# Peeling one head out of the projection and recurrence loops on the four compute engines, with the zero-valued semaphore waits guarded

A Trainium2 kernel in raw Bass, reviewed for correctness before it was run.

## The reference

~~~python
import jax, jax.numpy as jnp
from jax import lax
import numpy as np
D_MODEL = 1024
BATCH = 1
SEQ = 1024
DEPTH = 2
DEC_BATCH = 8
DEC_SEQ = 1
PAST_LEN = 4096
PAGE_SIZE = 128
N_A_LAYERS = DEPTH // 2
N_B_LAYERS = DEPTH - N_A_LAYERS
HG_HEAD_K = 128
HG_HEADS = D_MODEL // HG_HEAD_K
HG_HEAD_V = D_MODEL // HG_HEADS
HG_KEY_DIM = HG_HEADS * HG_HEAD_K
HG_VAL_DIM = HG_HEADS * HG_HEAD_V
HG_CHUNK = 64
ATT_HEAD_DIM = 64
ATT_Q_HEADS = D_MODEL // ATT_HEAD_DIM
ATT_KV_HEADS = max(1, ATT_Q_HEADS // 8)
ATT_GROUP = ATT_Q_HEADS // ATT_KV_HEADS
ATT_Q_DIM = ATT_Q_HEADS * ATT_HEAD_DIM
WINDOW = 128
ATT_BLOCK = WINDOW
ROPE_THETA = 500000.0
ROT_DIM = ATT_HEAD_DIM // 4
NORM_EPS = 1e-6
MASK_VALUE = -1e30
kernel_name = 'yoco_hgrn2_swa_sink_decode_step'
F32 = jnp.float32
def _rmsnorm(x, g):
    xf = x.astype(F32)
    r = lax.rsqrt(jnp.mean(xf * xf, axis=-1, keepdims=True) + NORM_EPS)
    return (xf * r * g.astype(F32)).astype(x.dtype)
def _rope(x, pos):
    half = ROT_DIM // 2
    inv_freq = 1.0 / (ROPE_THETA ** (jnp.arange(half, dtype=F32) * 2.0 / ROT_DIM))
    ang = pos.astype(F32)[:, None] * inv_freq[None, :]
    cos = jnp.cos(ang)[None, :, None, :]
    sin = jnp.sin(ang)[None, :, None, :]
    xf = x.astype(F32)
    x1, x2, rest = xf[..., :half], xf[..., half:ROT_DIM], xf[..., ROT_DIM:]
    out = jnp.concatenate([x1 * cos - x2 * sin, x2 * cos + x1 * sin, rest], axis=-1)
    return out.astype(x.dtype)
def _chunked_gated_recurrence(q, k, v, log_f, s0):
    B, T, H, _ = q.shape
    dv = v.shape[-1]
    C = min(HG_CHUNK, T)
    pad = (-T) % C
    n = (T + pad) // C
    def blocks(a):
        a = jnp.pad(a, ((0, 0), (0, pad), (0, 0), (0, 0)))
        return a.reshape(B, n, C, H, a.shape[-1]).transpose(1, 0, 3, 2, 4)
    causal = jnp.tril(jnp.ones((C, C), dtype=bool))[:, :, None]
    def step(S, inp):
        qc, kc, vc, lc = inp
        b = jnp.cumsum(lc, axis=2)
        o = jnp.einsum('bhtd,bhde->bhte', qc * jnp.exp(b), S)
        diff = b[:, :, :, None, :] - b[:, :, None, :, :]
        decay = jnp.where(causal, jnp.exp(jnp.where(causal, diff, 0.0)), 0.0)
        a = jnp.einsum('bhtd,bhsd,bhtsd->bhts', qc, kc, decay)
        o = o + jnp.einsum('bhts,bhse->bhte', a, vc)
        b_end = b[:, :, -1:, :]
        S = (jnp.exp(b_end[:, :, 0, :])[..., None] * S
             + jnp.einsum('bhsd,bhse->bhde', kc * jnp.exp(b_end - b), vc))
        return S, o
    s_fin, o = lax.scan(step, s0, (blocks(q), blocks(k), blocks(v), blocks(log_f)))
    o = o.transpose(1, 0, 3, 2, 4).reshape(B, n * C, H, dv)[:, :T]
    return o, s_fin
def _hgrn2_layer(h, s0, norm_g, w_in, lb, gnorm, w_out):
    B, T, _ = h.shape
    u = _rmsnorm(h, norm_g) @ w_in
    q, f, i, g = jnp.split(u, [HG_KEY_DIM, 2 * HG_KEY_DIM, 2 * HG_KEY_DIM + HG_VAL_DIM], axis=-1)
    q = jax.nn.silu(q.astype(F32)).reshape(B, T, HG_HEADS, HG_HEAD_K)
    f = f.astype(F32).reshape(B, T, HG_HEADS, HG_HEAD_K)
    lb = lb.astype(F32).reshape(HG_HEADS, HG_HEAD_K)
    log_f = jax.nn.log_sigmoid(f) + jnp.log1p(lb * jnp.exp(-f))
    k = (1.0 - lb) * jax.nn.sigmoid(-f)
    v = i.astype(F32).reshape(B, T, HG_HEADS, HG_HEAD_V)
    o, s_new = _chunked_gated_recurrence(q, k, v, log_f, s0.astype(F32))
    o = _rmsnorm(o, gnorm).reshape(B, T, HG_VAL_DIM)
    y = (o * jax.nn.silu(g.astype(F32))).astype(h.dtype) @ w_out
    return h + y, s_new.astype(s0.dtype)
def _shared_kv(h, kv_norm, w_kv, pos):
    B, T, _ = h.shape
    u = _rmsnorm(h, kv_norm) @ w_kv
    k, v = jnp.split(u, 2, axis=-1)
    k = _rope(k.reshape(B, T, ATT_KV_HEADS, ATT_HEAD_DIM), pos)
    v = v.reshape(B, T, ATT_KV_HEADS, ATT_HEAD_DIM)
    return k, v
def _sink_attention(q, k, v, mask, sinks):
    scale = ATT_HEAD_DIM ** -0.5
    s = jnp.einsum('bnqkgd,bnskd->bnkgqs', q.astype(F32), k.astype(F32)) * scale
    valid = mask[None, :, None, None]
    s = jnp.where(valid, s, MASK_VALUE)
    sink = sinks.astype(F32)[None, None, :, :, None, None]
    m = jnp.maximum(jnp.max(s, axis=-1, keepdims=True), sink)
    p = jnp.where(valid, jnp.exp(s - m), 0.0)
    denom = jnp.sum(p, axis=-1, keepdims=True) + jnp.exp(sink - m)
    return jnp.einsum('bnkgqs,bnskd->bnqkgd', p / denom, v.astype(F32))
def _swa_layer(h, k, v, pos, past_k, past_v, norm_g, w_in, sinks, w_out):
    B, T, _ = h.shape
    u = _rmsnorm(h, norm_g) @ w_in
    q, gate = jnp.split(u, [ATT_Q_DIM], axis=-1)
    q = _rope(q.reshape(B, T, ATT_Q_HEADS, ATT_HEAD_DIM), pos)
    q = q.reshape(B, T, ATT_KV_HEADS, ATT_GROUP, ATT_HEAD_DIM)
    sinks_g = sinks.reshape(ATT_KV_HEADS, ATT_GROUP)
    if past_k is None:
        nb = T // ATT_BLOCK
        qb = q.reshape(B, nb, ATT_BLOCK, ATT_KV_HEADS, ATT_GROUP, ATT_HEAD_DIM)
        def band(a):
            ab = a.reshape(B, nb, ATT_BLOCK, ATT_KV_HEADS, ATT_HEAD_DIM)
            prev = jnp.concatenate([jnp.zeros_like(ab[:, :1]), ab[:, :-1]], axis=1)
            return jnp.concatenate([prev, ab], axis=2)
        tq = jnp.arange(ATT_BLOCK)[:, None]
        j = jnp.arange(2 * ATT_BLOCK)[None, :]
        rel = tq + ATT_BLOCK - j
        mask = ((rel >= 0) & (rel <= WINDOW))[None]
        mask = mask & ((jnp.arange(nb)[:, None, None] > 0) | (j[None] >= ATT_BLOCK))
        o = _sink_attention(qb, band(k), band(v), mask, sinks_g)
    else:
        w = past_k.shape[1]
        kk = jnp.concatenate([past_k.astype(k.dtype), k], axis=1)[:, None]
        vv = jnp.concatenate([past_v.astype(v.dtype), v], axis=1)[:, None]
        kpos = jnp.concatenate([pos[0] - w + jnp.arange(w, dtype=pos.dtype), pos])
        rel = pos[:, None] - kpos[None, :]
        mask = ((rel >= 0) & (rel <= WINDOW))[None]
        o = _sink_attention(q[:, None], kk, vv, mask, sinks_g)
    o = o.reshape(B, T, ATT_Q_DIM)
    y = (o * jax.nn.silu(gate.astype(F32))).astype(h.dtype) @ w_out
    return h + y
def _trunk(x, pos, s0, past_k, past_v, a_norm, a_w_in, a_lb_logits, a_gnorm, a_w_out,
           kv_norm, w_kv, b_norm, b_w_in, b_sinks, b_w_out, final_norm):
    p = jax.nn.softmax(a_lb_logits.astype(F32), axis=0)
    lbs = jnp.cumsum(p, axis=0) - p[0:1]
    h = x
    new_states = []
    k = v = None
    for layer in range(DEPTH):
        if layer < N_A_LAYERS:
            h, s = _hgrn2_layer(h, s0[layer], a_norm[layer], a_w_in[layer], lbs[layer],
                                a_gnorm[layer], a_w_out[layer])
            new_states.append(s)
        else:
            if layer == N_A_LAYERS:
                k, v = _shared_kv(h, kv_norm, w_kv, pos)
            j = layer - N_A_LAYERS
            h = _swa_layer(h, k, v, pos, past_k, past_v, b_norm[j], b_w_in[j], b_sinks[j], b_w_out[j])
    return _rmsnorm(h, final_norm), jnp.stack(new_states), k, v
def setup_inputs(seed: int = 0) -> dict:
    key = jax.random.key(seed)
    ks = jax.random.split(key, 20)
    D = D_MODEL
    w_rows = min(WINDOW, PAST_LEN)
    a_in = 2 * HG_KEY_DIM + 2 * HG_VAL_DIM
    b_in = 2 * ATT_Q_DIM
    kv_out = 2 * ATT_KV_HEADS * ATT_HEAD_DIM
    nrm = jax.random.normal
    return {
        'x_prompt': nrm(ks[0], (BATCH, SEQ, D), F32),
        'x_sample': nrm(ks[1], (DEC_BATCH, DEC_SEQ, D), F32),
        'state_hgrn': 0.5 * nrm(ks[2], (N_A_LAYERS, DEC_BATCH, HG_HEADS, HG_HEAD_K, HG_HEAD_V), F32),
        'cache_k_win': nrm(ks[3], (DEC_BATCH, w_rows, ATT_KV_HEADS, ATT_HEAD_DIM), F32),
        'cache_v_win': nrm(ks[4], (DEC_BATCH, w_rows, ATT_KV_HEADS, ATT_HEAD_DIM), F32),
        'a_norm': 1.0 + 0.05 * nrm(ks[5], (N_A_LAYERS, D), F32),
        'a_w_in': nrm(ks[6], (N_A_LAYERS, D, a_in), F32) * D ** -0.5,
        'a_lb_logits': nrm(ks[7], (N_A_LAYERS, HG_KEY_DIM), F32),
        'a_gnorm': 1.0 + 0.05 * nrm(ks[8], (N_A_LAYERS, HG_HEAD_V), F32),
        'a_w_out': nrm(ks[9], (N_A_LAYERS, HG_VAL_DIM, D), F32) * HG_VAL_DIM ** -0.5,
        'kv_norm': 1.0 + 0.05 * nrm(ks[10], (D,), F32),
        'w_kv': nrm(ks[11], (D, kv_out), F32) * D ** -0.5,
        'b_norm': 1.0 + 0.05 * nrm(ks[12], (N_B_LAYERS, D), F32),
        'b_w_in': nrm(ks[13], (N_B_LAYERS, D, b_in), F32) * D ** -0.5,
        'b_sinks': nrm(ks[14], (N_B_LAYERS, ATT_Q_HEADS), F32),
        'b_w_out': nrm(ks[15], (N_B_LAYERS, ATT_Q_DIM, D), F32) * ATT_Q_DIM ** -0.5,
        'final_norm': 1.0 + 0.05 * nrm(ks[16], (D,), F32),
    }
def reference(x_prompt, x_sample, state_hgrn, cache_k_win, cache_v_win, a_norm, a_w_in,
              a_lb_logits, a_gnorm, a_w_out, kv_norm, w_kv, b_norm, b_w_in, b_sinks,
              b_w_out, final_norm):
    bp, tp, _ = x_prompt.shape
    ts = x_sample.shape[1]
    s0_prompt = jnp.zeros((N_A_LAYERS, bp, HG_HEADS, HG_HEAD_K, HG_HEAD_V), x_prompt.dtype)
    pos_p = jnp.arange(tp, dtype=jnp.int32)
    pos_s = PAST_LEN + jnp.arange(ts, dtype=jnp.int32)
    y_prompt, st_p, k_p, v_p = _trunk(x_prompt, pos_p, s0_prompt, None, None,
                                      a_norm, a_w_in, a_lb_logits, a_gnorm, a_w_out,
                                      kv_norm, w_kv, b_norm, b_w_in, b_sinks, b_w_out, final_norm)
    y_sample, st_s, k_s, v_s = _trunk(x_sample, pos_s, state_hgrn, cache_k_win, cache_v_win,
                                      a_norm, a_w_in, a_lb_logits, a_gnorm, a_w_out,
                                      kv_norm, w_kv, b_norm, b_w_in, b_sinks, b_w_out, final_norm)
    w_keep = min(WINDOW, tp)
    return (y_prompt, y_sample, st_p, st_s, k_p[:, -w_keep:], v_p[:, -w_keep:], k_s, v_s)
_drawn_inputs = setup_inputs
def setup_inputs(seed=0):
    import zlib
    import numpy as np
    out = dict(_drawn_inputs(seed))
    spreads = {}
    factors = {'b_norm': 8.0, 'b_sinks': 8.0}
    for name, (base, spread) in spreads.items():
        noise = np.random.default_rng([zlib.crc32(name.encode()), seed]).standard_normal(out[name].shape)
        drawn = base * np.exp(spread * noise) if base else spread * noise
        out[name] = __import__('jax').numpy.asarray(drawn.astype(out[name].dtype))
    for name, factor in factors.items():
        out[name] = (out[name] * factor).astype(out[name].dtype)
    return out
~~~

## The kernel before

This version passed the check below.

Parts that the change does not touch are left out, as marked.

~~~python
from contextlib import ExitStack
from types import SimpleNamespace
import concourse.bass as bass
from concourse import mybir
D = 1024
P = 128
KT = D // P
SEQ, DEC = 1024, 8
T = SEQ + DEC
NU = 3
TU = T // NU
HEADS = 8
NC = SEQ // P
LEVELS = (64, 32, 16, 8, 4, 2, 1)
NL = len(LEVELS)
HP = 8
EPS = 1e-6
MASKED = -1e30
N_G = 3 * HEADS
N_AO = N_G + HEADS
N_KV = N_AO + KT
N_BQ = N_KV + 2
N_BG = N_BQ + HP
N_BO = N_BG + HP
NBLK = N_BO + KT
GAIN_A, GAIN_O, GAIN_KV, GAIN_B, GAIN_F = range(5)
GROUPS = ([("VT0", "act"), ("VT1", "act"), ("D0", "dve"), ("D1", "dve")]
# ... lines 28 to 30 left out
NGROUP = len(GROUPS)
GINDEX = {name: i for i, (name, _) in enumerate(GROUPS)}
NBANK_R = 5
READS = {e: [n for n, who in GROUPS if who == e] for e in ("act", "dve")}
def build(nc, ctx, ins, outs):
    fp32, fp32r, bf16, u8 = mybir.dt.float32, mybir.dt.float32r, mybir.dt.bfloat16, mybir.dt.uint8
    ALU, ACT = mybir.AluOpType, mybir.ActivationFunctionType
    AX = mybir.AxisListType
    x_d, w_d, gain_d, lbl_d, st_d, lmask_d, ident_d, cs_d, amask_d, smask_d, sink_d, sinks_d, kc_d, vc_d = ins
    y_d, stp_d, sts_d, kwin_d, vwin_d = outs
    h1_d = nc.dram_tensor("h1_spill", [P, KT, T], fp32, kind="Internal").ap()
    sg_d = nc.dram_tensor("gate_spill", [P, HP, T], fp32, kind="Internal").ap()
# ... lines 43 to 53 left out
    XH, XL = sb("XH", [P, KT, T], fp32r), sb("XL", [P, KT, T], fp32r)
    A = sb("A", [P, KT, T], fp32)
    WR = sb("WR", [P, 3, KT, P], fp32)
    WH, WL = sb("WH", [P, 3, KT, P], fp32r), sb("WL", [P, 3, KT, P], fp32r)
    RB = sb("RB", [P, T], fp32)
# ... lines 59 to 66 left out
    RAWV, RAWF, RAWQ = (sb(n, [P, T], fp32, ra) for n in ("RAWV", "RAWF", "RAWQ"))
    TA = sb("TA", [P, T], fp32, ra)
    B = sb("B", [P, T], fp32, ra)
    K, Q = sb("K", [P, T], fp32, ra), sb("Q", [P, T], fp32, ra)
    X = [sb(f"X{i}", [P, T], fp32, ra) for i in range(3)]
    QE = sb("QE", [P, NC, P], fp32, ra)
    AT = sb("AT", [P, NC, P], fp32, ra)
    VH = sb("VH", [P, NC, P], fp32, ra)
    ST = sb("ST", [P, NC, P], fp32, ra)
    SS = sb("SS", [P, DEC, P], fp32, ra)
    VS = sb("VS", [P, DEC], fp32, ra)
    DEC_C = sb("DEC_C", [P, NC + DEC], fp32, ra)
# ... lines 79 to 85 left out
    KBH, KBL = sb("KBH", [P, 2, SEQ], fp32r, rb_), sb("KBL", [P, 2, SEQ], fp32r, rb_)
    VPH, VPL = sb("VPH", [P, NC, 192], fp32r, rb_), sb("VPL", [P, NC, 192], fp32r, rb_)
    EV, EV2 = sb("EV", [P, T], fp32, rb_), sb("EV2", [P, T], fp32, rb_)
    RES = [sb(f"RES{i}", [P, T], fp32, rb_) for i in range(2)]
# ... lines 90 to 95 left out
    KSN = sb("KSN", [P, DEC], fp32, rb_)
    rc = [rb_[0]]
    CS = sb("CS", [P, 2, T], fp32, rc)
    VN = sb("VN", [DEC, P], fp32, rc)
    rd = [rb_[0]]
    re_ = [rest]
    SQ = sb("SQ", [P, T], fp32, re_)
    SQA = sb("SQA", [P, T], fp32, re_)
    QNH, QNL = sb("QNH", [P, HP, P], fp32r, rd), sb("QNL", [P, HP, P], fp32r, rd)
    PTH, PTL = sb("PTH", [P, 2, 512], fp32r, rd), sb("PTL", [P, 2, 512], fp32r, rd)
    SP_ = [sb(f"SP{i}", [P, 4, 256], fp32, rd) for i in range(2)]
    rs = [rb_[0]]
    SST = sb("SST", [P, P], fp32, rs)
    SSN = sb("SSN", [P, P + DEC], fp32, rs)
    PST = sb("PST", [P, P], fp32, rs)
    PSN = sb("PSN", [DEC, P], fp32, rs)
    QS = sb("QS", [P, DEC, 2, HP], fp32, rs)
    G = [ctx.enter_context(nc.psum_tensor(f"G{i}", [P, 512], fp32)) for i in range(3)]
    R = [ctx.enter_context(nc.psum_tensor(f"R{i}", [P, 512], fp32)) for i in range(NBANK_R)]
    names = """const_in lbl_diff lbl_exp lb_done head_lb masks_done x_split sq_done sq_used ln_done rb_done
        raw_in0 raw_in1 raw_in2 gained hi_done lo_done unit_done unit_read group_done read_dve read_act
        f_soft b_log k_log k_exp lb_ln k_done b_add b_scan q_soft q_log q_sig q_done vs_done dec_done
        dif_done dif_exp level_done qe_exp qe_done ke_done vd_done ss_in ss_decayed ss_done st_step
        osq_done rn_done head_done stp_out sts_out setup_dve act_link
        g_soft g_log g_sig g_silu g_done
        cut_hi cut_lo res_in0 res_in1 h1_out sq1_done sq1_added sums1_done ln1_done rb1_done
# ... lines 122 to 126 left out
        y_done y_out""".split()
    s = SimpleNamespace(**{n: ctx.enter_context(nc.semaphore(n)) for n in names})
    x_in = [ctx.enter_context(nc.semaphore(f"x_in{k}")) for k in range(KT)]
    raw_in = (s.raw_in0, s.raw_in1, s.raw_in2)
    def lower(ap, h):
        return ap.rearrange("p (n two h) -> p n two h", two=2, h=h)[:, :, 0, :]
    def upper(ap, h):
        return ap.rearrange("p (n two h) -> p n two h", two=2, h=h)[:, :, 1, :]
    def seg(i):
        return slice(i * TU, (i + 1) * TU)
    def half(i):
        return slice(i * 512, (i + 1) * 512)
    def group_value(r, name):
        return r * NGROUP + GINDEX[name] + 1
    def read_value(r, name):
        who = GROUPS[GINDEX[name]][1]
        if who == "state":
            return s.st_step, NC * r + 4 * (int(name[1]) + 1)
        sem = s.read_act if who == "act" else s.read_dve
        return sem, (r + 1) * len(READS[who]) + READS[who].index(name) + 1
    def bank(name):
        return R[GINDEX[name] % NBANK_R]
    def pt_count(q, kb):
        return 2 * q + kb + 1 - min(q, 3) - 1 if q < 4 else 2 * q + kb + 1 - 4
    block = ctx.enter_context(nc.Block())
    @block.sync
    def _(sp):
        def load_weights(n, slot, wait=True):
            if wait:
                sp.wait_ge(s.lo_done, n - 2)
            sp.dma_start(WR[:, slot], w_d[n]).then_inc(raw_in[slot], 16)
        for k in range(KT):
            sp.dma_start(A[:, k, :], x_d[:, k, :]).then_inc(x_in[k], 16)
            if k < 3:
                load_weights(k, k, wait=False)
            if k == 0:
                for t, d in ((ident[:], ident_d), (gain[:], gain_d), (lbw[:, 0], lbl_d),
                             (TA[:, 0:NL * P // 2], lmask_d)):
                    sp.dma_start(t, d).then_inc(s.const_in, 16)
        def states(r, first=False):
            if not first:
                sp.wait_ge(s.sts_out, 16 * r)
                sp.wait_ge(s.group_done, group_value(r - 1, "OS"))
            sp.dma_start(SS[:], st_d[r]).then_inc(s.ss_in, 16)
        def store_states(r):
            sp.wait_ge(s.st_step, NC * (r + 1))
            sp.dma_start(stp_d[r], ST[:, NC - 1, :]).then_inc(s.stp_out, 16)
            sp.wait_ge(s.ss_done, r + 1)
            sp.dma_start(sts_d[r], SS[:]).then_inc(s.sts_out, 16)
        states(0, first=True)
        for j in range(3):
            load_weights(3 + j, j)
        with sp.Fori(2, HEADS) as h:
            load_weights(3 * h, 0)
            load_weights(3 * h + 1, 1)
# ... lines 182 to 190 left out
        def load_residual(use, src):
            if use >= 2:
                sp.wait_ge(s.unit_read, NU * (N_AO if use < KT else N_BO - KT) + NU * (use - 2) + 3)
            sp.dma_start(RES[use % 2][:], src).then_inc((s.res_in0, s.res_in1)[use % 2], 16)
        sp.wait_ge(s.stp_out, 16 * HEADS)
        sp.wait_ge(s.sts_out, 16 * HEADS)
        sp.wait_ge(s.g_done, HEADS)
# ... lines 198 to 247 left out
        for m in range(KT):
            sp.wait_ge(s.y_done, m + 1)
            sp.dma_start(y_d[:, m, :], A[:, m, :]).then_inc(s.y_out, 16)
        sp.wait_ge(s.k_out, 16)
        sp.wait_ge(s.y_out, 16 * KT)
    @block.gpsimd
    def _(pool):
        def gain_weights(n, slot, kind):
            uses = n // 3 if type(n) is int else None
            pool.wait_ge(raw_in[slot], 16 * (uses + 1) if uses is not None else 16 * (gain_weights.head + 1))
            nc.gpsimd.tensor_tensor(WR[:, slot], WR[:, slot], gain[:, kind, :].unsqueeze(2).broadcast_to([P, KT, P]),
                                    ALU.mult).then_inc(s.gained, 1)
        def difference(r, i, ref, blocks, width):
            nc.gpsimd.tensor_tensor(X[i % 3][:, 0:SEQ].rearrange("p (n w) -> p n w", w=width),
                                    B[:, 0:SEQ].rearrange("p (n w) -> p n w", w=width),
                                    B[:, ref:SEQ:width].unsqueeze(2).broadcast_to([P, blocks, width]),
                                    ALU.subtract).then_inc(s.dif_done, 1)
        def level(r, l):
            if l == 0:
                pool.wait_ge(s.b_scan, r + 1)
                pool.wait_ge(s.group_done, NGROUP * r)
            elif l < 3:
                pool.wait_ge(s.head_done, r)
            else:
                pool.wait_ge(s.group_done, group_value(r, f"L{LEVELS[l - 3]}"))
            h = LEVELS[l]
            difference(r, l, h - 1, SEQ // (2 * h), 2 * h)
        def recurrence(r, slot):
            if slot == 0:
                pool.wait_ge(s.b_log, r + 1)
                nc.gpsimd.tensor_tensor(K[:], B[:], RAWF[:], ALU.subtract).then_inc(s.k_log, 1)
            if slot == 1:
                pool.wait_ge(s.q_sig, r + 1)
                nc.gpsimd.tensor_tensor(Q[:], RAWQ[:], TA[:], ALU.mult).then_inc(s.q_done, 1)
                level(r, 0)
            if slot == 2:
                level(r, 1)
                level(r, 2)
            if slot == 3:
                level(r, 3)
                level(r, 4)
            if slot == 4:
                pool.wait_ge(s.qe_exp, r + 1)
                nc.gpsimd.tensor_tensor(QE[:].rearrange("p c w -> p (c w)"), QE[:].rearrange("p c w -> p (c w)"),
                                        Q[:, 0:SEQ], ALU.mult).then_inc(s.qe_done, 1)
                level(r, 5)
            if slot == 5:
                level(r, 6)
                pool.wait_ge(s.group_done, group_value(r, "L4"))
                difference(r, 7, P - 1, NC, P)
                pool.wait_ge(s.ss_in, 16 * (r + 1))
                pool.wait_ge(s.dec_done, r + 1)
                nc.gpsimd.tensor_tensor(SS[:], SS[:], DEC_C[:, NC:].unsqueeze(2).broadcast_to([P, DEC, P]),
                                        ALU.mult).then_inc(s.ss_decayed, 1)
            if slot == 6:
                pool.wait_ge(s.dif_exp, 8 * r + 8)
                nc.gpsimd.tensor_tensor(X[1][:, 0:SEQ], X[1][:, 0:SEQ], K[:, 0:SEQ], ALU.mult).then_inc(s.ke_done, 1)
            if slot == 7:
                pool.wait_ge(s.group_done, group_value(r, "L1"))
                pool.wait_ge(s.vs_done, r + 1)
                nc.gpsimd.tensor_tensor(X[0][:, 0:SEQ].rearrange("p (b e) -> p b e", b=DEC),
                                        ident[:].unsqueeze(1).broadcast_to([P, DEC, P]),
                                        VS[:].unsqueeze(2).broadcast_to([P, DEC, P]), ALU.mult).then_inc(s.vd_done, 1)
        pool.wait_ge(s.const_in, 16 * 4)
        for n in range(2):
            gain_weights(n, n, GAIN_A)
        def iteration(h, r):
            for slot in range(9):
                if slot % 3 == 0:
                    j = slot // 3
                    gain_weights.head = h if j == 0 else h + 1
                    gain_weights(3 * h + j + 2, (j + 2) % 3, GAIN_A)
                if r is not None:
                    recurrence(r, slot)
        iteration(0, None)
        with pool.Fori(1, HEADS) as h:
            iteration(h, h - 1)
        for slot in range(9):
            if slot % 3 == 0:
                n = N_G + slot // 3 + 2
                gain_weights(n, n % 3, GAIN_A)
            recurrence(HEADS - 1, slot)
        def silu_gate(m):
            pool.wait_ge(s.g_sig, m + 1)
            nc.gpsimd.tensor_tensor(TA[:], TA[:], (RAWV, RAWF)[m % 2][:], ALU.mult).then_inc(s.g_silu, 1)
        silu_gate(0)
        silu_gate(1)
        for m in range(3, HEADS):
            if N_G + m + 2 < N_AO:
                gain_weights(N_G + m + 2, (N_G + m + 2) % 3, GAIN_A)
            silu_gate(m - 1)
        silu_gate(HEADS - 1)
        def gain_of(n):
            return GAIN_O if n < N_KV else GAIN_KV if n < N_BQ else GAIN_B
        def prepare(n):
            if n < N_BO:
                gain_weights(n, n % 3, gain_of(n))
        def add_square(m, base):
            pool.wait_ge(s.sq1_done, base + m + 1)
            if m == 0:
                ins = nc.gpsimd.tensor_copy(SQA[:], SQ[:])
            else:
                pool.wait_ge(s.sq1_added, base + m)
                ins = nc.gpsimd.tensor_tensor(SQA[:], SQA[:], SQ[:], ALU.add)
            ins.then_inc(s.sq1_added, 1)
# ... lines 353 to 359 left out
        for j in range(HP):
            prepare(N_BQ + j + 2)
            pool.wait_ge(s.q_raw, j + 1)
            pool.wait_ge(s.q_shuffled, j + 1)
            nc.gpsimd.tensor_tensor(EV[:], EV[:], CS[:, 0], ALU.mult).then_inc(s.q_cos, 1)
        for j in range(HP):
            prepare(N_BG + j + 2)
            for p in range(4):
                q = 4 * j + p
                pool.wait_ge(s.rd_done, q + 1)
                keys = slice(P if j == 0 else 0, 2 * P)
                sp_ = SP_[q % 2][:, :, keys]
                nc.gpsimd.tensor_tensor(sp_, sp_, small[:, q % 2, 5, :].unsqueeze(2).broadcast_to(
                    [P, 4, keys.stop - keys.start]), ALU.mult).then_inc(s.p_done, 1)
                if p == 2:
                    pool.wait_ge(s.gate_sig, j + 1)
                    nc.gpsimd.tensor_tensor(EV2[:], EV2[:], EV[:], ALU.mult).then_inc(s.gate_silu, 1)
        for m in range(KT):
            add_square(m, KT)
    @block.scalar
    def _(act):
        nc.scalar.preload_act_table_set("natural_log_exp_and_others")
        def high_part(n, slot, first=False):
            act.wait_ge(s.gained, n + 1)
            if not first:
                act.wait_ge(s.unit_done, NU * n - 6)
            nc.scalar.activation(WH[:, slot], WR[:, slot], ACT.Copy).then_inc(s.hi_done, 1)
        def exp_halves(r, l):
            h = LEVELS[l]
            x = X[l % 3][:, 0:SEQ]
            act.wait_ge(s.dif_done, 8 * r + l + 1)
            nc.scalar.activation(lower(x, h), lower(x, h), ACT.Exp, scale=-1.0)
            nc.scalar.activation(upper(x, h), upper(x, h), ACT.Exp).then_inc(s.dif_exp, 1)
        NLINK = 5
        def recurrence(r, slot):
            link = [0]
            def chained(ins, r=r):
                link[0] += 1
                ins.then_inc(s.act_link, 1)
                act.wait_ge(s.act_link, NLINK * r + link[0])
            if slot == 0:
                act.wait_ge(s.unit_read, 9 * r + 6)
                act.wait_ge(s.q_done, r)
                act.wait_ge(s.masks_done, 1)
                chained(nc.scalar.activation(TA[:], RAWF[:], ACT.Abs))
                chained(nc.scalar.activation(TA[:], TA[:], ACT.Exp, scale=-1.0))
                nc.scalar.activation(TA[:], TA[:], ACT.Ln, bias=1.0).then_inc(s.f_soft, 1)
                for i in range(2):
                    act.wait_ge(s.group_done, group_value(r, f"VT{i}"))
                    nc.scalar.activation(VH[:, 4 * i:4 * i + 4].rearrange("p c w -> p (c w)"), bank(f"VT{i}")[:],
                                         ACT.Copy).then_inc(s.read_act, 1)
                act.wait_ge(s.k_log, r + 1)
                nc.scalar.activation(K[:], K[:], ACT.Exp).then_inc(s.k_exp, 1)
                chained(nc.scalar.activation(TA[:], RAWF[:], ACT.Exp, scale=-1.0))
                act.wait_ge(s.head_lb, r + 1)
                nc.scalar.activation(TA[:], TA[:], ACT.Ln, scale=lbh[:, 0:1], bias=1.0).then_inc(s.lb_ln, 1)
            link[0] = 3
            if slot == 1:
                act.wait_ge(s.unit_read, 9 * r + 9)
                act.wait_ge(s.b_add, r + 1)
                chained(nc.scalar.activation(TA[:], RAWQ[:], ACT.Abs))
                chained(nc.scalar.activation(TA[:], TA[:], ACT.Exp, scale=-1.0))
                nc.scalar.activation(TA[:], TA[:], ACT.Ln, bias=1.0).then_inc(s.q_soft, 1)
# ... lines 423 to 441 left out
            if slot == 7:
                for i in range(2):
                    act.wait_ge(s.group_done, group_value(r, f"T{i}"))
                    nc.scalar.activation(X[2][:, half(i)], bank(f"T{i}")[:], ACT.Copy).then_inc(s.read_act, 1)
            if slot == 8:
                sem, value = read_value(r, "OS")
                act.wait_ge(sem, value)
                nc.scalar.activation(X[0][:], X[2][:], ACT.Square).then_inc(s.osq_done, 1)
                for i in range(NU):
                    act.wait_ge(s.group_done, group_value(r, f"N{i}"))
                    nc.scalar.activation(X[1][:, seg(i)], bank(f"N{i}")[:, 0:TU], ACT.Ln, scale=1.0 / P, bias=eps[:]
                                         ).then_inc(s.read_act, 1)
                sem, value = read_value(r, "N2")
                act.wait_ge(sem, value)
                nc.scalar.activation(X[1][:], X[1][:], ACT.Exp, scale=-0.5).then_inc(s.rn_done, 1)
        act.wait_ge(s.lbl_diff, 1)
# ... lines 458 to 462 left out
            nc.scalar.activation(X[k % 3][:], A[:, k, :], ACT.Square).then_inc(s.sq_done, 1)
        act.wait_ge(s.setup_dve, 1)
        for n in range(2):
            high_part(n, n, first=True)
        act.wait_ge(s.sq_used, KT)
        for i in range(NU):
            ins = nc.scalar.activation(RB[:, seg(i)], R[i][:, 0:TU], ACT.Ln, scale=1.0 / D, bias=eps[:])
        ins.then_inc(s.ln_done, 1)
        act.wait_ge(s.ln_done, 1)
        nc.scalar.activation(RB[:], RB[:], ACT.Exp, scale=-0.5).then_inc(s.rb_done, 1)
        act.wait_ge(s.rb_done, 1)
        nc.scalar.activation(spare[:, 0:1], RB[:, 0:1], ACT.Copy).then_inc(s.read_act, len(READS["act"]))
        def iteration(h, r):
            for slot in range(9):
                if slot % 3 == 0:
                    j = slot // 3
                    high_part(3 * h + j + 2, (j + 2) % 3, first=(type(h) is int and h == 0 and j == 0))
                if r is not None:
                    recurrence(r, slot)
        iteration(0, None)
        with act.Fori(1, HEADS) as h:
            iteration(h, h - 1)
        for slot in range(9):
            if slot % 3 == 0:
                n = N_G + slot // 3 + 2
                high_part(n, n % 3)
            recurrence(HEADS - 1, slot)
        link = [NLINK * HEADS]
        def chained(ins):
            link[0] += 1
            ins.then_inc(s.act_link, 1)
            act.wait_ge(s.act_link, link[0])
        def silu_gate(m):
            raw = (RAWV, RAWF)[m % 2]
            act.wait_ge(s.unit_read, NU * (N_G + m) + 3)
            if m:
                act.wait_ge(s.g_done, m)
            chained(nc.scalar.activation(TA[:], raw[:], ACT.Abs))
            chained(nc.scalar.activation(TA[:], TA[:], ACT.Exp, scale=-1.0))
            nc.scalar.activation(TA[:], TA[:], ACT.Ln, bias=1.0).then_inc(s.g_soft, 1)
            act.wait_ge(s.g_log, m + 1)
# ... lines 504 to 627 left out
    def _(dve):
# ... lines 629 to 635 left out
        def merge(r, name, out, mask, data):
            dve.wait_ge(s.group_done, group_value(r, name))
            sem, value = read_value(r, name)
            dve.wait_ge(sem, value - 1)
            nc.vector.memset(tick[:], 0.0)
            nc.vector.copy_predicated(out, mask, data).then_inc(s.read_dve, 1)
        def merge_diagonal(r, i):
            merge(r, f"D{i}", AT[:, 4 * i:4 * i + 4], imask[:].unsqueeze(1).broadcast_to([P, 4, P]),
                  bank(f"D{i}")[:].rearrange("p (c w) -> p c w", c=4))
        def merge_level(r, l):
            h = LEVELS[l]
            nb = P // (2 * h)
            merge(r, f"L{h}", AT[:].rearrange("p c (n two h) -> p c n two h", two=2, h=h)[:, :, :, 1, :],
                  lmask[:, l, :].rearrange("p (n h) -> p n h", h=h).unsqueeze(1).broadcast_to([P, NC, nb, h]),
                  bank(f"L{h}")[:].rearrange("p (c n h) -> p c n h", c=NC, h=h))
        def decayed(r, l):
            h = LEVELS[l]
            x = X[l % 3][:, 0:SEQ]
            dve.wait_ge(s.dif_exp, 8 * r + l + 1)
            nc.vector.tensor_tensor(lower(x, h), lower(x, h), lower(K[:, 0:SEQ], h), ALU.mult)
            nc.vector.tensor_tensor(upper(x, h), upper(x, h), upper(Q[:, 0:SEQ], h), ALU.mult
                                    ).then_inc(s.level_done, 1)
        def recurrence_make(r, slot):
            if slot == 0:
                dve.wait_ge(s.lb_ln, r)
                nc.vector.tensor_copy(lbh[:], lb2[:, r, :]).then_inc(s.head_lb, 1)
                dve.wait_ge(s.unit_read, 9 * r + 3)
                dve.wait_ge(s.vd_done, r)
                nc.vector.tensor_copy(VS[:], RAWV[:, SEQ:T]).then_inc(s.vs_done, 1)
                dve.wait_ge(s.f_soft, r + 1)
                dve.wait_ge(s.unit_read, 9 * r + 6)
                nc.vector.scalar_tensor_tensor(B[:], RAWF[:], 0.0, TA[:], ALU.min, ALU.subtract).then_inc(s.b_log, 1)
                dve.wait_ge(s.k_exp, r + 1)
                dve.wait_ge(s.head_lb, r + 1)
                nc.vector.tensor_scalar(K[:], K[:], lbh[:, 1:2], None, ALU.mult).then_inc(s.k_done, 1)
                dve.wait_ge(s.lb_ln, r + 1)
                dve.wait_ge(s.b_log, r + 1)
                nc.vector.tensor_tensor(B[:], B[:], TA[:], ALU.add).then_inc(s.b_add, 1)
                dve.wait_ge(s.b_add, r + 1)
                nc.vector.tensor_tensor_scan(B[:], carry[:], B[:], 0.0, ALU.mult, ALU.add).then_inc(s.b_scan, 1)
            if slot == 1:
                dve.wait_ge(s.q_soft, r + 1)
                dve.wait_ge(s.unit_read, 9 * r + 9)
                nc.vector.scalar_tensor_tensor(Q[:], RAWQ[:], 0.0, TA[:], ALU.min, ALU.subtract).then_inc(s.q_log, 1)
            if slot == 2:
                dve.wait_ge(s.k_done, r + 1)
                dve.wait_ge(s.q_done, r + 1)
                decayed(r, 0)
                decayed(r, 1)
# ... lines 685 to 693 left out
        def recurrence_read(r, slot):
# ... lines 695 to 699 left out
                merge_level(r, 1)
                merge_level(r, 2)
            if slot == 4:
                merge_level(r, 3)
            if slot == 5:
                merge_level(r, 4)
                merge_level(r, 5)
            if slot == 6:
                merge_level(r, 6)
            if slot == 8:
                for i in range(2):
                    dve.wait_ge(s.group_done, group_value(r, f"VB{i}"))
                    nc.vector.tensor_tensor(X[1][:, half(i)].rearrange("p (b e) -> p b e", b=4),
                                            bank(f"VB{i}")[:].rearrange("p (b e) -> p b e", b=4),
                                            K[:, SEQ + 4 * i:SEQ + 4 * i + 4].unsqueeze(2).broadcast_to([P, 4, P]),
                                            ALU.mult).then_inc(s.read_dve, 1)
                dve.wait_ge(*read_value(r, "VB1"))
                dve.wait_ge(s.ss_decayed, r + 1)
                nc.vector.tensor_tensor(SS[:], SS[:], X[1][:, 0:SEQ].rearrange("p (b e) -> p b e", b=DEC), ALU.add
                                        ).then_inc(s.ss_done, 1)
                dve.wait_ge(s.stp_out, 16 * r)
                for c in range(NC):
                    ps = bank(f"S{c // 4}")[:, (c % 4) * P:(c % 4 + 1) * P]
                    if c % 4 == 0:
                        dve.wait_ge(s.group_done, group_value(r, f"S{c // 4}"))
                    if c == 0:
                        ins = nc.vector.tensor_copy(ST[:, 0, :], ps)
                    else:
                        dve.wait_ge(s.st_step, NC * r + c)
                        ins = nc.vector.scalar_tensor_tensor(ST[:, c, :], ST[:, c - 1, :], DEC_C[:, c:c + 1], ps,
                                                             ALU.mult, ALU.add)
                    ins.then_inc(s.st_step, 1)
        def finish_head(r):
            for name, cols in (("O0", half(0)), ("O1", half(1)), ("OS", slice(SEQ, T))):
                dve.wait_ge(s.group_done, group_value(r, name))
                nc.vector.tensor_copy(X[2][:, cols], bank(name)[:, 0:cols.stop - cols.start]).then_inc(s.read_dve, 1)
            dve.wait_ge(s.rn_done, r + 1)
            nc.vector.tensor_tensor(A[:, r, :], X[2][:], X[1][:], ALU.mult).then_inc(s.head_done, 1)
        nc.vector.memset(ones[:], 1.0)
        nc.vector.memset(eps[:], EPS).then_inc(s.setup_dve, 1)
        nc.vector.memset(carry[:], 1.0).then_inc(s.setup_dve, 1)
# ... lines 741 to 761 left out
            dve.wait_ge(x_in[k], 16)
            nc.vector.tensor_copy(XH[:, k, :], A[:, k, :]).then_inc(s.x_split, 1)
            dve.wait_ge(s.x_split, 2 * k + 1)
            nc.vector.tensor_tensor(XL[:, k, :], A[:, k, :], XH[:, k, :].bitcast(fp32), ALU.subtract
                                    ).then_inc(s.x_split, 1)
        dve.wait_ge(s.rb_done, 1)
        dve.wait_ge(s.masks_done, 1)
        def iteration(h, r):
            for slot in range(9):
                j, i = divmod(slot, 3)
                if i == 0:
                    rest_part(3 * h + j + 2, (j + 2) % 3)
                if r is not None:
                    recurrence_make(r, slot)
                evacuate(9 * h + slot, i, (RAWV, RAWF, RAWQ)[j])
                if r is not None:
                    recurrence_read(r, slot)
            if r is not None:
                finish_head(r)
        iteration(0, None)
        with dve.Fori(1, HEADS) as h:
            iteration(h, h - 1)
        def gate_raw(m):
            return (RAWV, RAWF)[m % 2]
        def silu_gate_log(m):
            dve.wait_ge(s.g_soft, m + 1)
            nc.vector.scalar_tensor_tensor(TA[:], gate_raw(m)[:], 0.0, TA[:], ALU.min, ALU.subtract
                                           ).then_inc(s.g_log, 1)
        def silu_gate_apply(m):
            dve.wait_ge(s.g_silu, m + 1)
            nc.vector.tensor_tensor(A[:, m, :], A[:, m, :], TA[:], ALU.mult).then_inc(s.g_done, 1)
        for slot in range(9):
            m, i = divmod(slot, 3)
            if i == 0:
                rest_part(N_G + m + 2, (N_G + m + 2) % 3)
            recurrence_make(HEADS - 1, slot)
            if m < 2:
                evacuate(NU * (N_G + m) + i, i, gate_raw(m))
            recurrence_read(HEADS - 1, slot)
        finish_head(HEADS - 1)
        dve.wait_ge(s.head_done, HEADS)
        silu_gate_log(0)
        silu_gate_apply(0)
# ... lines 805 to 835 left out
        SWAP = [*range(8, 16), *range(0, 8), *range(16, 32)]
# ... lines 837 to 997 left out
    def _(pe):
        def unit(n, slot, i, first=False, split=None):
            if i == 0:
                pe.wait_ge(s.lo_done, n + 1)
            if not first:
                pe.wait_ge(s.unit_read, NU * n + i - 2)
            for k in range(KT):
                if split is not None:
                    pe.wait_ge(split, 2 * k + 2)
                for p, (w, x) in enumerate(((WH, XH), (WH, XL), (WL, XH))):
# ... lines 1008 to 1010 left out
        def open_group(r, name):
# ... lines 1012 to 1014 left out
            else:
                last = max(x for x in range(NGROUP) if x % NBANK_R == GINDEX[name] % NBANK_R)
                sem, value = read_value(r - 1, GROUPS[last][0])
                pe.wait_ge(sem, value)
            return bank(name)
        def transposed(r, name, src, i):
            b = open_group(r, name)
            for c in range(4):
                ins = nc.tensor.transpose(b[:, c * P:(c + 1) * P], src[:, (4 * i + c) * P:(4 * i + c + 1) * P], ident[:])
            ins.then_inc(s.group_done, 1)
        def level(r, l):
            h = LEVELS[l]
            pe.wait_ge(s.level_done, NL * r + l + 1)
            b = open_group(r, f"L{h}")
            for c in range(NC):
                x = X[l % 3][:, c * P:(c + 1) * P]
                ins = nc.tensor.matmul(b[:, c * 64:(c + 1) * 64].rearrange("p (n h) -> p n h", h=h), x, upper(x, h),
                                       start=True, stop=True)
            ins.then_inc(s.group_done, 1)
        def recurrence(r, slot):
            if slot == 2:
                pe.wait_ge(s.k_done, r + 1)
                pe.wait_ge(s.q_done, r + 1)
                for i in range(2):
                    b = open_group(r, f"D{i}")
                    for c in range(4):
                        cols = slice((4 * i + c) * P, (4 * i + c + 1) * P)
                        ins = nc.tensor.matmul(b[:, c * P:(c + 1) * P], K[:, cols], Q[:, cols], start=True, stop=True)
                    ins.then_inc(s.group_done, 1)
                level(r, 0)
            if slot == 3:
# ... lines 1046 to 1058 left out
            if slot == 8:
                pe.wait_ge(s.vd_done, r + 1)
                for i in range(2):
                    b = open_group(r, f"VB{i}")
                    nc.tensor.matmul(b[:], ones[:], X[0][:, half(i)], start=True, stop=True
                                     ).then_inc(s.group_done, 1)
                for i in range(2):
                    pe.wait_ge(*read_value(r, f"T{i}"))
                    b = open_group(r, f"S{i}")
                    for c in range(4):
                        ins = nc.tensor.matmul(b[:, c * P:(c + 1) * P], X[2][:, (4 * i + c) * P:(4 * i + c + 1) * P],
                                               VH[:, 4 * i + c, :], start=True, stop=True)
                    ins.then_inc(s.group_done, 1)
        def finish_head(r):
            pe.wait_ge(*read_value(r, "L1"))
            pe.wait_ge(s.qe_done, r + 1)
            for i in range(2):
                b = open_group(r, f"O{i}")
                for c in range(4 * i, 4 * i + 4):
                    cols = b[:, (c % 4) * P:(c % 4 + 1) * P]
                    ins = nc.tensor.matmul(cols, VH[:, c, :], AT[:, c, :], start=True, stop=(c == 0))
                    if c:
                        pe.wait_ge(s.st_step, NC * r + c)
                        ins = nc.tensor.matmul(cols, ST[:, c - 1, :], QE[:, c, :], start=False, stop=True)
                ins.then_inc(s.group_done, 1)
            pe.wait_ge(s.ss_done, r + 1)
            b = open_group(r, "OS")
            for n in range(DEC):
                ins = nc.tensor.matmul(b[:, n:n + 1], SS[:, n, :], Q[:, SEQ + n:SEQ + n + 1], start=True, stop=True)
            ins.then_inc(s.group_done, 1)
            pe.wait_ge(s.osq_done, r + 1)
            for i in range(NU):
                b = open_group(r, f"N{i}")
                nc.tensor.matmul(b[:, 0:TU], ones[:], X[0][:, seg(i)], start=True, stop=True).then_inc(s.group_done, 1)
        pe.wait_ge(s.setup_dve, 1)
        for k in range(KT):
            pe.wait_ge(s.sq_done, k + 1)
            for i in range(NU):
                ins = nc.tensor.matmul(R[i][:, 0:TU], ones[:], X[k % 3][:, seg(i)], start=(k == 0), stop=(k == KT - 1))
            ins.then_inc(s.sq_used, 1)
        def iteration(h, r):
            if r is not None:
                pe.wait_ge(s.unit_read, 9 * r + 3)
                for i in range(2):
                    transposed(r, f"VT{i}", RAWV, i)
            for slot in range(9):
                j, i = divmod(slot, 3)
                zero = type(h) is int and h == 0
                unit(3 * h + j, j, i, first=zero and j == 0, split=s.x_split if zero and slot == 0 else None)
                if r is not None:
                    recurrence(r, slot)
            if r is not None:
                finish_head(r)
        iteration(0, None)
        with pe.Fori(1, HEADS) as h:
            iteration(h, h - 1)
        pe.wait_ge(s.unit_read, NU * N_G - 6)
        for i in range(2):
            transposed(HEADS - 1, f"VT{i}", RAWV, i)
        for slot in range(9):
            m, i = divmod(slot, 3)
            unit(N_G + m, (N_G + m) % 3, i)
            recurrence(HEADS - 1, slot)
        finish_head(HEADS - 1)
        for n in range(N_G + 3, N_AO):
            for i in range(NU):
                unit(n, n % 3, i)
        def first_block(n, stage):
            pe.wait_ge(s.lo_done, n + 1)
            for k in range(KT):
                pe.wait_ge(s.cut_lo, KT * stage + k + 1)
                for i in range(NU):
                    if k == 0:
                        pe.wait_ge(s.unit_read, NU * n + i - 2)
                    for p, (w, x) in enumerate(((WH, XH), (WH, XL), (WL, XH))):
# ... lines 1134 to 1234 left out
def kernel(**inputs):
    import numpy as np
    from concourse import bacc
    from concourse.bass_utils import run_bass_kernel_spmd
# ... lines 1239 to 1272 left out
    arrays = {
# ... lines 1274 to 1276 left out
        "sink": np.broadcast_to(sk, (P, 16)), "sinks": np.tile(v["b_sinks"][0], DEC)[:, None],
# ... lines 1278 to 1284 left out
    ins = [nc.dram_tensor(k, a.shape, mybir.dt.from_np(a.dtype), kind="ExternalInput").ap() for k, a in arrays.items()]
    out = [nc.dram_tensor(k, sh, mybir.dt.float32, kind="ExternalOutput").ap() for k, sh in outs.items()]
    with ExitStack() as ctx:
        build(nc, ctx, ins, out)
    got = run_bass_kernel_spmd(nc, [arrays], core_ids=[0]).results[0]
# ... lines 1290 to 1294 left out
~~~

## The change

The loop over heads on gpsimd, scalar, vector and tensor starts one trip later. The trip that projects head 1 and runs the recurrence of head 0 becomes straight code, `iteration(1, 0)`, with Python integers for both indices. A small helper, `later`, leaves out a wait whose value is a constant zero, because head 0 has no predecessor to wait for, and keeps the wait when the value is a loop expression or positive. Each engine keeps the same instruction order, and semaphore totals stay the same.

~~~diff
--- before.py
+++ after.py
@@ -143,8 +143,11 @@
         if who == "state":
             return s.st_step, NC * r + 4 * (int(name[1]) + 1)
         sem = s.read_act if who == "act" else s.read_dve
         return sem, (r + 1) * len(READS[who]) + READS[who].index(name) + 1
+    def later(eng, sem, value):
+        if type(value) is not int or value > 0:
+            eng.wait_ge(sem, value)
     def bank(name):
         return R[GINDEX[name] % NBANK_R]
     def pt_count(q, kb):
         return 2 * q + kb + 1 - min(q, 3) - 1 if q < 4 else 2 * q + kb + 1 - 4
@@ -264,11 +267,11 @@
                                     ALU.subtract).then_inc(s.dif_done, 1)
         def level(r, l):
             if l == 0:
                 pool.wait_ge(s.b_scan, r + 1)
-                pool.wait_ge(s.group_done, NGROUP * r)
+                later(pool, s.group_done, NGROUP * r)
             elif l < 3:
-                pool.wait_ge(s.head_done, r)
+                later(pool, s.head_done, r)
             else:
                 pool.wait_ge(s.group_done, group_value(r, f"L{LEVELS[l - 3]}"))
             h = LEVELS[l]
             difference(r, l, h - 1, SEQ // (2 * h), 2 * h)
@@ -319,9 +322,10 @@
                     gain_weights(3 * h + j + 2, (j + 2) % 3, GAIN_A)
                 if r is not None:
                     recurrence(r, slot)
         iteration(0, None)
-        with pool.Fori(1, HEADS) as h:
+        iteration(1, 0)
+        with pool.Fori(2, HEADS) as h:
             iteration(h, h - 1)
         for slot in range(9):
             if slot % 3 == 0:
                 n = N_G + slot // 3 + 2
@@ -398,9 +402,9 @@
                 ins.then_inc(s.act_link, 1)
                 act.wait_ge(s.act_link, NLINK * r + link[0])
             if slot == 0:
                 act.wait_ge(s.unit_read, 9 * r + 6)
-                act.wait_ge(s.q_done, r)
+                later(act, s.q_done, r)
                 act.wait_ge(s.masks_done, 1)
                 chained(nc.scalar.activation(TA[:], RAWF[:], ACT.Abs))
                 chained(nc.scalar.activation(TA[:], TA[:], ACT.Exp, scale=-1.0))
                 nc.scalar.activation(TA[:], TA[:], ACT.Ln, bias=1.0).then_inc(s.f_soft, 1)
@@ -479,9 +483,10 @@
                     high_part(3 * h + j + 2, (j + 2) % 3, first=(type(h) is int and h == 0 and j == 0))
                 if r is not None:
                     recurrence(r, slot)
         iteration(0, None)
-        with act.Fori(1, HEADS) as h:
+        iteration(1, 0)
+        with act.Fori(2, HEADS) as h:
             iteration(h, h - 1)
         for slot in range(9):
             if slot % 3 == 0:
                 n = N_G + slot // 3 + 2
@@ -656,12 +661,12 @@
             nc.vector.tensor_tensor(upper(x, h), upper(x, h), upper(Q[:, 0:SEQ], h), ALU.mult
                                     ).then_inc(s.level_done, 1)
         def recurrence_make(r, slot):
             if slot == 0:
-                dve.wait_ge(s.lb_ln, r)
+                later(dve, s.lb_ln, r)
                 nc.vector.tensor_copy(lbh[:], lb2[:, r, :]).then_inc(s.head_lb, 1)
                 dve.wait_ge(s.unit_read, 9 * r + 3)
-                dve.wait_ge(s.vd_done, r)
+                later(dve, s.vd_done, r)
                 nc.vector.tensor_copy(VS[:], RAWV[:, SEQ:T]).then_inc(s.vs_done, 1)
                 dve.wait_ge(s.f_soft, r + 1)
                 dve.wait_ge(s.unit_read, 9 * r + 6)
                 nc.vector.scalar_tensor_tensor(B[:], RAWF[:], 0.0, TA[:], ALU.min, ALU.subtract).then_inc(s.b_log, 1)
@@ -716,9 +721,9 @@
                 dve.wait_ge(*read_value(r, "VB1"))
                 dve.wait_ge(s.ss_decayed, r + 1)
                 nc.vector.tensor_tensor(SS[:], SS[:], X[1][:, 0:SEQ].rearrange("p (b e) -> p b e", b=DEC), ALU.add
                                         ).then_inc(s.ss_done, 1)
-                dve.wait_ge(s.stp_out, 16 * r)
+                later(dve, s.stp_out, 16 * r)
                 for c in range(NC):
                     ps = bank(f"S{c // 4}")[:, (c % 4) * P:(c % 4 + 1) * P]
                     if c % 4 == 0:
                         dve.wait_ge(s.group_done, group_value(r, f"S{c // 4}"))
@@ -778,9 +783,10 @@
                     recurrence_read(r, slot)
             if r is not None:
                 finish_head(r)
         iteration(0, None)
-        with dve.Fori(1, HEADS) as h:
+        iteration(1, 0)
+        with dve.Fori(2, HEADS) as h:
             iteration(h, h - 1)
         def gate_raw(m):
             return (RAWV, RAWF)[m % 2]
         def silu_gate_log(m):
@@ -1109,9 +1115,10 @@
                     recurrence(r, slot)
             if r is not None:
                 finish_head(r)
         iteration(0, None)
-        with pe.Fori(1, HEADS) as h:
+        iteration(1, 0)
+        with pe.Fori(2, HEADS) as h:
             iteration(h, h - 1)
         pe.wait_ge(s.unit_read, NU * N_G - 6)
         for i in range(2):
             transposed(HEADS - 1, f"VT{i}", RAWV, i)
~~~

## The check

The check is the build for the chip, then a run in the instruction-level simulator with its race detector on. The run must end, and the outputs must be finite and agree with the reference within bounds. The ways it can end:

A. it passes
B. a data race: two accesses to the same memory (SBUF, PSUM or DRAM) that nothing orders, a PSUM bank conflict among them
C. a semaphore race: a wait that different increments can meet, or an increment or clear that is not ordered with a wait and can change what the wait sees
D. deadlock or hang: instructions wait on each other for ever, whether the build finds the cycle, the simulator stops, or the run times out
E. NaN or inf turns up in an output or on the way
F. wrong values: finite, but they differ from the reference by more than the check allows
G. a read of memory that was never written or still holds another tile's data, or an access out of bounds
H. the build refuses the kernel: no space, an operand or instruction that the hardware rules do not allow, or a check of the builder such as low-precision accumulation
I. the chip stops the program with an error

## The review, before the run

The change makes one trip static on four engines. The risks are a path that behaves differently for integer indices, a wait value that turns zero or negative, and a loop that disagrees with the peeled trip.

**Trip counts.** Each engine now runs `iteration(0, None)`, `iteration(1, 0)`, trips h = 2..7 with r = 1..6, and then the tail with r = 7. That covers projection heads 0..7 and recurrences 0..7 once each, as before. All four engines are changed alike. The sync queue already had `sp.Fori(2, HEADS)` and is untouched. No increment is gained or lost.

**Integer branches.**
- `gain_weights` with n = 5, 6, 7 takes `uses = n // 3` = 1, 2, 2 and waits for 32, 48, 48. The loop form `16 * (gain_weights.head + 1)` gave the same values for h = 1.
- In `high_part`, `first` needs `h == 0`, so n = 5 waits for `unit_done` ≥ 9. This is right.
- On the tensor engine `zero` is false for h = 1, so `first` is false and `split` is None. Unit 3 waits for `unit_read` ≥ 7.
- `lb2[:, r, :]` and `A[:, r, :]` already run with an integer r in the tail.

**Waits at r = 0.**
- The values that become zero in the visible code are `NGROUP * r`, `head_done, r`, `q_done, r`, `lb_ln, r`, `vd_done, r` and `16 * r` on `stp_out`. All six go through `later`.
- The rest are positive: `unit_read` 3, 6 and 9; `dif_done` l + 1; `st_step` at c ≥ 1; `act_link` 1..5.
- `merge` waits for `value - 1`. The `(r + 1) * len(READS[who])` offset keeps that above zero.

**r - 1 = -1 in `open_group`.** `read_value(-1, name)` gives index + 1 for the act and dve groups, which is positive. The scalar engine's setup seeds `read_act` with `len(READS["act"])`, and the offset implies a matching dve seed in omitted setup code. A state group would give -4 or 0. The last group on each of the five banks should be among O1, OS, N0, N1, N2 by the order of `finish_head`, and none of those is a state group.

**Waits inside the loop.** For a loop expression `type(value) is not int` holds, so `later` still emits the wait on trips 2..7. In the tail the values are positive integers, so those waits are emitted too.

**Lost ordering.** A wait for zero orders nothing, so dropping it removes no edge. X is used during setup by the squares and sums. Pool's `level(0, 0)` still waits for `b_scan` ≥ 1, which follows `rb_done`, which follows `sq_used` ≥ KT. VS, lbh, TA and ST have no earlier head to protect.

**Buffers reused.**
- RAWV is evacuated for head 1 only after `unit_done` of a unit that the tensor engine issues after the VT transposes.
- RAWF and RAWQ are overwritten at slots 3 and 6. By then DVE has passed `lb_ln`, `k_exp` and `q_done`.
- QE, AT, K and Q keep their waits on group counts and on DVE order.

**PSUM.** Bank rotation and `start` flags are unchanged. The Trainium skill's page "PSUM — Partial Sum Buffer" says two engines may not touch one bank and quadrant together. `open_group` and the `merge` waits carry the same numbers as before.

**Numerics and shapes.** No operand, dtype or order of arithmetic changes. The extra straight code needs no SBUF or PSUM.

**Least trusted place.** The omitted middle of the scalar `recurrence` (slots 1 to 6) could hold one more r-scaled wait, now a constant zero. It should not need one. The writes of QE and DEC_C can be ordered by `b_scan`, which follows DVE's previous `finish_head`. Even if such a wait exists, it is met at once unless the builder refuses it.

Chances: A 0.91, B 0.02, C 0.02, D 0.01, E 0.005, F 0.01, G 0.005, H 0.015, I 0.005.

Forecast: A

## The result

The version passed the check.

## Which parts matter

Each of these was run through the same check:

- the change without its part at lines 268 to 323 (from `pool.wait_ge(s.group_done, NGROUP * r)`) of the kernel before: passed the check
- the change without its part at lines 483 to 663 (from `with act.Fori(1, HEADS) as h:`) of the kernel before: passed the check

## Why

The change keeps every wait value that could bind and every increment. Only its form differs: one trip that used a loop register is now written with integers.

**Trip coverage.** Gpsimd, scalar, vector and tensor each run `iteration(0, None)`, then `iteration(1, 0)`, then trips h = 2 to 7, then the tail with r = 7. Recurrences 0 to 7 and projection heads 0 to 7 each run once, as before. Starting the loop at 2 without the line `iteration(1, 0)` on an engine would have left its semaphores short of the totals the tail waits for (not run).

**The engines need not be peeled together.** One run left out the gpsimd part, so that engine kept its loop from 1 and its plain waits while the other three were peeled. It passed. Another left out the scalar engine's peel together with the `lb_ln` and `vd_done` guards on the vector engine, and passed too. So the outcome of the check does not depend on peeling gpsimd, or on peeling scalar, along with the others.

**Zero waits.** At r = 0 the guarded values are `NGROUP * r`, `head_done, r`, `q_done, r`, `lb_ln, r`, `vd_done, r` and `16 * r`. The printed code raises these semaphores and lowers none of them, so these waits order nothing on that trip. In the second left-out run the vector engine still ran `iteration(1, 0)`, so `dve.wait_ge(s.lb_ln, r)` and `dve.wait_ge(s.vd_done, r)` had the constant 0. The check accepted them, so those two guards are not needed to pass.

**Waits that must stay.** `later` tests `type(value) is not int` first, so a loop expression always gets its wait. If the helper had also dropped those, no printed wait in the loop would be on `stp_out`, the semaphore of the DMA `sp.dma_start(stp_d[r], ST[:, NC - 1, :])` (not run).

**Integer branches.** In the printed code, three places besides `later` treat an integer index specially.
- In `gain_weights`, `uses = n // 3` gives 1, 2, 2 for n = 5, 6, 7. The waits are 32, 48 and 48, equal to the loop form for h = 1.
- In `high_part` the flag is `first=(type(h) is int and h == 0 and j == 0)`. For h = 1 it is false, so n = 5 waits for `unit_done` at 9, when units 0 to 2 are finished and slot 2 of WH is free. A test of the type alone would have dropped that wait.
- On the tensor engine `zero = type(h) is int and h == 0` is false. Unit 3 therefore waits for `unit_read` at 7, 8 and 9 before it starts each of its three parts.

**PSUM banks on the first head.** `open_group` may ask for `read_value(r - 1, ...)` with r - 1 = -1. `finish_head` opens O1, OS, N0, N1 and N2 last, one on each of the five banks, and none is a state group. For these the value is the reader's index plus one. The scalar engine's seed, `.then_inc(s.read_act, len(READS["act"]))`, covers its share. These values are the same as in the loop form.

**Not settled.** No run leaves out the vector or tensor peel, or the `q_done` or `stp_out` guard alone, so nothing shows whether those parts matter to the check. No run shows a time, so any gain from the peel is open.

## On a chip

No chip run and no timing is shown, so speed is open. The Trainium skill's page "Advanced Engine Details and Errata" gives instruction cache lines of 16 KB, which is 256 instructions, so the added straight code may change instruction fetch; whether it helps or costs time rests on nothing shown.

## The review in hindsight

The forecast was right. The deciding step was "A wait for zero orders nothing, so dropping it removes no edge", joined with the check that `type(value) is not int` keeps the waits of trips 2 to 7. Working out the integer branches with numbers closed the other real opening, since `first` and `zero` both test for an integer.

The review left one condition open: a constant-zero wait "is met at once unless the builder refuses it". The run without the scalar peel and the two vector guards answers this for `lb_ln` and `vd_done`: the check accepts a constant wait of 0 there. No real flaw in the argument shows.

## What to carry to other kernels

When a loop trip is peeled into straight code, list every branch that tests whether an index is an integer and work out its result for the new integer. Then compare each wait value with the loop form. A greater-or-equal wait for zero on a semaphore that nothing lowers orders nothing and may go, but a helper that removes it must keep the waits whose values are loop expressions. Leaving out one engine's peel at a time tests, as far as the check can see, whether the engines depend on being peeled together.
